# A change to a kernel

A Trainium2 kernel in raw Bass for eight cores. Each change is traced through the code before it is run; then its result is given, and at the end why.

## The inputs

From the reference program:

~~~python
D_MODEL = 1024
BATCH = 1
SEQ = 1024
DEPTH = 1
N_HEADS_A = 16
N_KV_A = 2
HEAD_DIM_A = 64
GROUP_A = N_HEADS_A // N_KV_A
CMP_BLOCK = 32
CMP_STRIDE = 16
CMP_HIDDEN = 128
SEL_BLOCK = 64
SEL_TOPK = 16
WINDOW = 512
Q_BLOCK = 128
N_HEADS_R = 4
KEY_DIM_R = 128
VAL_DIM_R = 256
RET_CHUNK = 128
D_FF = ((8 * D_MODEL + 767) // 768) * 256
ROPE_THETA = 10000.0
EPS = 1e-6
NEG = -1e30
BIG = 1e9
W_Q_A = N_HEADS_A * HEAD_DIM_A
W_KV_A = 3 * 2 * N_KV_A * HEAD_DIM_A
W_G_A = 3 * N_HEADS_A
W_Q_R = N_HEADS_R * KEY_DIM_R
W_K_R = N_HEADS_R * KEY_DIM_R
W_V_R = N_HEADS_R * VAL_DIM_R
W_G_R = N_HEADS_R * VAL_DIM_R
W_MERGE = 2 * D_MODEL
IN_WIDTHS = (W_Q_A, W_KV_A, W_G_A, W_Q_R, W_K_R, W_V_R, W_G_R, W_MERGE)
IN_SPLITS = tuple(int(v) for v in np.cumsum(IN_WIDTHS)[:-1])
N_IN = sum(IN_WIDTHS)
kernel_name = "nsa_retention_gated_hybrid_block"
_drawn_inputs = setup_inputs
def setup_inputs(seed: int = 0) -> dict:
    key = jax.random.key(seed)
    ks = jax.random.split(key, 20)
    f32 = jnp.float32
    L = DEPTH
    nrm = lambda k, shape, s: jax.random.normal(k, shape, f32) * s
    gain = lambda k: 1.0 + 0.1 * jax.random.normal(k, (L, D_MODEL), f32)
    cmp_in = CMP_BLOCK * HEAD_DIM_A
    return {
        "x": jax.random.normal(ks[0], (BATCH, SEQ, D_MODEL), f32),
        "g_pre_mix": gain(ks[1]),
        "w_in": nrm(ks[2], (L, D_MODEL, N_IN), D_MODEL ** -0.5),
        "cmp_pos_k": nrm(ks[3], (L, CMP_BLOCK, HEAD_DIM_A), 0.1),
        "cmp_w1_k": nrm(ks[4], (L, cmp_in, CMP_HIDDEN), cmp_in ** -0.5),
        "cmp_w2_k": nrm(ks[5], (L, CMP_HIDDEN, HEAD_DIM_A), CMP_HIDDEN ** -0.5),
        "cmp_pos_v": nrm(ks[6], (L, CMP_BLOCK, HEAD_DIM_A), 0.1),
        "cmp_w1_v": nrm(ks[7], (L, cmp_in, CMP_HIDDEN), cmp_in ** -0.5),
        "cmp_w2_v": nrm(ks[8], (L, CMP_HIDDEN, HEAD_DIM_A), CMP_HIDDEN ** -0.5),
        "w_branch_a": nrm(ks[9], (L, N_HEADS_A * HEAD_DIM_A, D_MODEL), (N_HEADS_A * HEAD_DIM_A) ** -0.5),
        "w_branch_b": nrm(ks[10], (L, N_HEADS_R * VAL_DIM_R, D_MODEL), (N_HEADS_R * VAL_DIM_R) ** -0.5),
        "w_out": nrm(ks[11], (L, D_MODEL, D_MODEL), D_MODEL ** -0.5),
        "g_post_mix": gain(ks[12]),
        "g_pre_ffn": gain(ks[13]),
        "w_ffn_gate": nrm(ks[14], (L, D_MODEL, D_FF), D_MODEL ** -0.5),
        "w_ffn_up": nrm(ks[15], (L, D_MODEL, D_FF), D_MODEL ** -0.5),
        "w_ffn_down": nrm(ks[16], (L, D_FF, D_MODEL), D_FF ** -0.5),
        "g_post_ffn": gain(ks[17]),
    }
def setup_inputs(seed=0):
    import zlib
    import numpy as np
    out = dict(_drawn_inputs(seed))
    spreads = {}
    factors = {'cmp_pos_k': 8.0}
    for name, (base, spread) in spreads.items():
        noise = np.random.default_rng([zlib.crc32(name.encode()), seed]).standard_normal(out[name].shape)
        drawn = base * np.exp(spread * noise) if base else spread * noise
        out[name] = __import__('jax').numpy.asarray(drawn.astype(out[name].dtype))
    for name, factor in factors.items():
        out[name] = (out[name] * factor).astype(out[name].dtype)
    return out
~~~

## The kernel

This version passes the check below. Parts that the changes do not touch are left out, as marked.

~~~python
from contextlib import ExitStack
import concourse.bass as bass
from concourse import mybir
F32 = mybir.dt.float32
FR = mybir.dt.float32r
ALU = mybir.AluOpType
ACT = mybir.ActivationFunctionType
AX = mybir.AxisListType
P = 128
CORES = 8
S = 1024
D = 1024
KC = D // P
CH = S // P
OWN = CH - 1
WIN0 = OWN - 4
NWIN = CH - WIN0
# ... lines 18 to 20 left out
HEADS = 16
NCMP = 63
CPITCH = NCMP + 3
RH = 4
DV = 256
FF = 2816
FCH = FF // 256
EPS = 1e-6
ATT_SCALE = DH ** -0.5
PV_GROUPS = 2 * HEADS
BLOCK = 2048
B_KV, B_KR, B_KW, B_QA, B_GATE, B_QR, B_VR, B_FILL = 0, 2, 4, 5, 9, 10, 12, 16
FILLERS = ("gate",) * 2 + ("merge",) * 4 + ("b",) * 2
N_FILL, FIRST_B = len(FILLERS), FILLERS.index("b")
B_WA = B_FILL + 2 * N_FILL
B_WO, B_FFN = B_WA + 4, B_WA + 8
GATE_UP = [(B_FFN, B_FFN + 2), (B_FFN + 1, B_FFN + 3), (B_FFN + 4, B_FFN + 5)]
GATE_UP += [(B_FFN + 6 + 3 * j, B_FFN + 7 + 3 * j) for j in range(FCH - 3)]
DOWN = [B_FFN + 8 + 3 * j for j in range(FCH - 3)] + [B_FFN + 3 * FCH - 3 + j for j in range(3)]
NB = B_FFN + 3 * FCH
B_W1 = NB
ATT_SPLITS = range(B_FILL + 4, B_WA + 3)
POOL_SPLITS = [B_FILL + 1, B_FILL + 2, B_FILL + 3, *ATT_SPLITS]
WHOLE = (B_WO, B_WO + 1)
# ... lines 45 to 59 stand in the diff
N_MASK = 2 * P + DH
C_W2K, C_W2V = C_MASK + N_MASK, C_MASK + N_MASK + P
C_POS = C_W2V + DH
C_ROPEA, C_ROPER = C_POS + 32, C_POS + 32 + 96
C_DEC = C_ROPER + 192
N_CONST = C_DEC + RH * P
def layer(nc, xt_d, x_d, w_d, const_d, rope_d, pad_d, gain_d, out_d):
    with ExitStack() as ctx:
        def sem(name):
            return ctx.enter_context(nc.semaphore(name))
        def tile(scope, name, shape, dt=F32):
            return scope.enter_context(nc.sbuf_tensor(name, [P, *shape], dt))
        def weight_slots(scope, name, n):
# ... lines 73 to 81 stand in the diff
        qscale = tile(ctx, "query_scale", [RH])
        aqscale = tile(ctx, "att_query_scale", [1])
        tot = tile(ctx, "row_stats", [16])
        bst, mv, lnv = tile(ctx, "ret_bn", [RH, 6]), tile(ctx, "ret_mean_var", [RH, 2]), tile(ctx, "ret_ln", [3, RH])
        ps = ctx.enter_context(nc.psum_tensor("ps", [P, 8, HALF], F32))
        ident = const[:, C_ID:C_ID + P]
        scb = ExitStack()
# ... lines 89 to 105 stand in the diff
        xr = tile(sc1, "x_rows", [2, D])
        xsh = tile(sc1, "x_rows_hi", [D], FR)
        xsl = tile(sc1, "x_rows_lo", [D], FR)
        kph = tile(sc1, "ret_k_hi", [2, RH * P], FR)
        kpl = tile(sc1, "ret_k_lo", [2, RH * P], FR)
        kev = tile(sc1, "ret_k_even", [RH * P])
        rt = tile(sc1, "rope_part", [RH * P])
        rope = tile(sc1, "rope_tables", [CH, 288])
        junk1 = tile(sc1, "x_squares", [D])
        sc1.close()
        sc2 = ExitStack()
        sc2a = ExitStack()
        w1 = [tile(sc2a, f"cmp_w1_{c}", [BLOCK]) for c in "kv"]
        sc2a.close()
        mlog = tile(sc2, "merge_gates", [2 * D])
        pth = [tile(sc2, "probs_T_hi_even", [2, HALF], FR)]
        ret = tile(sc2, "ret_y", [RH, DV])
        kk = tile(sc2, "sel_k_hi_twice", [KV, S], FR)
        kkw = tile(sc2, "win_cmp_k_hi_twice", [KV, NWIN * P + DH], FR)
        klo = tile(sc2, "sel_k_lo_pad", [KV, S], FR)
        klw = tile(sc2, "win_cmp_k_lo_pad", [KV, NWIN * P + DH], FR)
        kch, kcl = kkw[:, :, NWIN * P:], klw[:, :, NWIN * P:]
        maskr = tile(sc2, "masks_r", [N_MASK], FR)
        identr = tile(sc2, "ident_r", [P], FR)
        gates = tile(sc2, "gates", [3 * HEADS])
        sc2b = ExitStack()
        kcs = tile(sc2b, "cmp_in_k", [KV, 16 * CPITCH])
        vcs = tile(sc2b, "cmp_in_v", [KV, 16 * CPITCH])
        qrow = tile(sc2b, "q_rows", [D])
        qt = tile(sc2b, "q_rope_part", [HALF])
        qrr = tile(sc2b, "ret_q_rows", [RH * P])
        GH = tile(sc2b, "ret_state_pre_hi", [KC, P], FR)
        GL = tile(sc2b, "ret_state_pre_lo", [KC, P], FR)
# ... lines 139 to 145 left out
        sc2b.close()
        sc3 = ExitStack()
        q2 = tile(sc3, "q_hi_lo", [HEADS, P], FR)
        Ps = tile(sc3, "probs_sel", [3, S])
        ya, yb, yT = (tile(sc3, n, [P]) for n in ("att_y_near", "att_y_far", "att_y_T"))
        q1 = tile(sc3, "q_hi_one", [4, P], FR)
        Pw = tile(sc3, "probs_win_cmp", [3, NWIN * P + DH])
        pth.append(tile(sc3, "probs_T_hi_odd", [2, HALF], FR))
# ... lines 154 to 166 stand in the diff
        glog = tile(scg, "ret_gate", [D])
        scg.close()
# ... lines 169 to 179 stand in the diff
        sc4a.close()
        sg = tile(sc4, "silu_gate", [2, 256])
        hd = tile(sc4, "ffn_hidden", [2, 256])
        hth = tile(sc4, "ffn_hidden_T_hi", [2, 256], FR)
        htl = tile(sc4, "ffn_hidden_T_lo", [2, 256], FR)
        xown = tile(sc4, "x_own", [D])
        xg = tile(sc4, "x_own_gained", [D])
# ... lines 187 to 192 stand in the diff
        first_loaded, first_hi, first_lo = sem("first_half_loaded"), sem("first_half_hi"), sem("first_half_lo")
        def place_of(b):
            return FIRST.index(b) if b < len(FIRST) else b
        w1_loaded = [sem("cmp_w1_k_loaded"), sem("cmp_w1_v_loaded")]
        block_hi, block_hi_dve = sem("block_hi"), sem("block_hi_dve")
        block_lo, block_lo_pool = sem("block_lo"), sem("block_lo_pool")
        multiplied = sem("blocks_multiplied")
        gains_loaded, consts_loaded, rope_loaded = sem("gains_loaded"), sem("consts_loaded"), sem("rope_loaded")
        pads_loaded, late_loaded = sem("pads_loaded"), sem("late_rows_loaded")
        mid_loaded, end_loaded = sem("post_mix_gain_loaded"), sem("post_ffn_gain_loaded")
        block = ctx.enter_context(nc.Block())
# ... lines 204 to 210 stand in the diff
        def n_mult(b):
            return b - 4
        def load_sp(sp, b):
            before = earlier(b)
            if before is not None and before < 5:
# ... lines 216 to 237 stand in the diff
            if b in DVE_HI:
                engine.wait_ge(block_hi_dve, DVE_HI.index(b) + 1)
            else:
                engine.wait_ge(block_hi, sum(e not in DVE_HI and e not in WHOLE for e in range(place_of(b) + 1)))
        def split_pool(pool, b):
            wait_hi(pool, b)
            hi, lo = split_of(b)
            nc.gpsimd.tensor_tensor(lo, raw_of(b), hi.bitcast(F32), ALU.subtract).then_inc(block_lo_pool, 1)
        def half_split_pool(pool, b, half):
            if half == 0:
                wait_hi(pool, b)
            at = slice(half * BLOCK // 2, (half + 1) * BLOCK // 2)
            hi, lo = split_of(b)
            done = nc.gpsimd.tensor_tensor(lo[:, at], raw_of(b)[:, at], hi[:, at].bitcast(F32), ALU.subtract)
            if half == 1:
                done.then_inc(block_lo_pool, 1)
        def wait_split(pe, b):
            if b in POOL_SPLITS:
                pe.wait_ge(block_lo_pool, POOL_SPLITS.index(b) + 1)
            else:
                pe.wait_ge(block_lo, sum(e not in POOL_SPLITS and e not in WHOLE for e in range(place_of(b) + 1)))
        def split_dve(dve, b):
            wait_hi(dve, b)
            hi, lo = split_of(b)
            nc.vector.tensor_tensor(lo, raw_of(b), hi.bitcast(F32), ALU.subtract).then_inc(block_lo, 1)
        def matmul3(out, xh_, xl_, wh_, wl_, first, last):
            nc.tensor.matmul(out, xh_, wh_, start=first, stop=False)
            nc.tensor.matmul(out, xl_, wh_, start=False, stop=False)
            return nc.tensor.matmul(out, xh_, wl_, start=False, stop=last)
        def project_pe(pe, out, xh, xl, b, n, per, k0=0, k1=KC, wait=True, count=True):
            for k in range(k0, k1):
# ... lines 269 to 271 left out
                elif wait and r == 0:
                    wait_split(pe, blk)
                hi, lo = split_of(blk)
                at = slice(r * n, (r + 1) * n)
                mm = matmul3(out, xh[:, k, :], xl[:, k, :], hi[:, at], lo[:, at], k == 0, k == KC - 1)
                if count and r == per - 1:
                    mm.then_inc(multiplied, 1)
# ... lines 279 to 291 left out
        XH, XL = x_of(OWN)
# ... lines 293 to 341 left out
        def x_sq_act(act, c):
# ... lines 343 to 345 left out
            nc.scalar.activation(junk1[:], xr[:, c % 2, :], ACT.Square, accum_out=ss[:, c:c + 1]).then_inc(x_sq, 1)
        def x_rms_act(act, c):
            act.wait_ge(x_ms, c + 1)
            nc.scalar.activation(rms[:, c:c + 1], ms[:, c:c + 1], ACT.Sqrt).then_inc(x_rms, 1)
# ... lines 350 to 365 left out
        def keys_out_act(act, c):
# ... lines 367 to 370 left out
            for h in range(RH):
                at = slice(h * P, (h + 1) * P)
                nc.scalar.activation(key_rows(c)[:, at], ps[:, 3 + c % 2, at], ACT.Copy,
                                     scale=kscale[:, c, h:h + 1]).then_inc(kr_out, 1)
        def stage1_act(act):
# ... lines 376 to 380 left out
            nc.scalar.activation(split_of(b)[0][:, 0:BLOCK // 2], raw_of(b)[:, 0:BLOCK // 2], ACT.Copy).then_inc(first_hi, 1)
            x_hi_act(act, 1, first=True)
            act.wait_ge(raw_loaded[SLOT[b]], 16)
            nc.scalar.activation(split_of(b)[0][:, BLOCK // 2:], raw_of(b)[:, BLOCK // 2:], ACT.Copy).then_inc(block_hi, 1)
# ... lines 385 to 398 left out
            for c in range(1, CH):
# ... lines 400 to 407 left out
                if c >= WIN0:
                    act.wait_ge(kw_done, c - WIN0 + 1)
                    nc.scalar.activation(wrows[:, :, c - WIN0, :], ps[:, 2, 0:2 * P].rearrange("p (a n) -> p a n", a=2), ACT.Copy,
                                         scale=rstd[:, c:c + 1]).then_inc(kw_out, 1)
# ... lines 412 to 421 left out
        def x_mean_dve(dve, c):
            col = slice(c, c + 1)
            dve.wait_ge(x_sq, c + 1)
            nc.vector.tensor_scalar(ms[:, col], ss[:, col], 1.0 / D, EPS, ALU.mult, ALU.add).then_inc(x_ms, 1)
        def x_scale_dve(dve, c):
            col = slice(c, c + 1)
            dve.wait_ge(x_rms, c + 1)
            nc.vector.reciprocal(rstd[:, col], rms[:, col]).then_inc(x_rstd, 1)
# ... lines 430 to 434 left out
            else:
                nc.vector.tensor_scalar(kscale[:, c, :], decay, rstd[:, col], None, ALU.mult).then_inc(x_ks, 1)
                nc.vector.tensor_scalar(aqscale[:], rstd[:, col], ATT_SCALE, None, ALU.mult).then_inc(aq_scale, 1)
        def state_dve(dve, c):
            for f in range(KC):
# ... lines 440 to 442 left out
                if c == 0:
                    nc.vector.tensor_scalar(G[:, f, :], ps[:, 5 + i % 3, :], g, None, ALU.mult).then_inc(g_added, 1)
                else:
                    dve.wait_ge(g_added, i - KC + 1)
                    nc.vector.scalar_tensor_tensor(out=G[:, f, :], in0=ps[:, 5 + i % 3, :], scalar=g, in1=G[:, f, :],
                                                   op0=ALU.mult, op1=ALU.add).then_inc(g_added, 1)
# ... lines 449 to 454 left out
        def stage1_dve(dve):
            def first_block(at, hi_done, lo_done):
                dve.wait_ge(hi_done, 1)
                raw, (hi, lo) = raw_of(FIRST[0]), split_of(FIRST[0])
                nc.vector.tensor_tensor(lo[:, at], raw[:, at], hi[:, at].bitcast(F32), ALU.subtract).then_inc(lo_done, 1)
# ... lines 460 to 487 left out
        def rope_pool(pool, x, part, table, heads, half, done):
# ... lines 489 to 493 left out
            tt(p4[:, :, 0, :], x4[:, :, 1, :], of(2), ALU.mult).then_inc(rope_step, 1)
            tt(p4[:, :, 1, :], x4[:, :, 0, :], of(1), ALU.mult).then_inc(rope_step, 1)
# ... lines 496 to 499 left out
            tt(x3, x3, cos, ALU.mult).then_inc(rope_step, 1)
            steps[0] += 1
            pool.wait_ge(rope_step, steps[0])
            tt(x, x, part, ALU.add).then_inc(done, 1)
        def x_gain_pool(pool, c, first=False):
# ... lines 505 to 510 left out
            nc.gpsimd.tensor_tensor(xt[:, c % 2, k], xt[:, c % 2, k], g, ALU.mult).then_inc(x_gain, 1)
# ... lines 512 to 540 left out
        def stage1_sp(sp):
            def x_turned(c, k, loaded):
                sp.dma_start(xt[:, c % 2, k], xt_d[c, :, k.start * P:k.stop * P].rearrange("p (k n) -> p k n", n=P)).then_inc(loaded, 16)
            def x_rows(c):
                sp.dma_start(xr[:, c % 2, :], x_d[c * P:(c + 1) * P, :]).then_inc(xr_loaded[c % 2], 16)
            sp.dma_start(const[:, 0:C_ID], const_d[:, 0:C_ID]).then_inc(gains_loaded, 16)
            b = FIRST[0]
            for c in range(2):
                at = slice(c * BLOCK // 2, (c + 1) * BLOCK // 2)
                x_turned(c, x_part(c, True), x_first_loaded[c])
                sp.dma_start(raw_of(b)[:, at], w_d[b, :, at]).then_inc(raw_loaded[SLOT[b]] if c else first_loaded, 16)
# ... lines 552 to 558 left out
            sp.dma_start(rope[:], rope_d).then_inc(rope_loaded, 16)
            sp.dma_start(const[:, C_ID:], const_d[:, C_ID:]).then_inc(consts_loaded, 16)
            for c in range(2, CH):
                sp.wait_ge(x_lo, x_n(c - 2))
                x_turned(c, x_part(c, False), xt_loaded[c % 2])
                sp.wait_ge(xs_lo, c - 1)
# ... lines 565 to 596 left out
        def values_pe(pe, h):
            if h == 0:
                pe.wait_ge(kr_out, RH * CH)
# ... lines 600 to 648 left out
        def stage2_pe(pe):
# ... lines 650 to 668 left out
            pe.wait_ge(kr_roped, CH)
# ... lines 670 to 703 left out
        def turned_keys_act(act, i):
            hi, _, at, w = turned_keys(i)
# ... lines 706 to 710 left out
        def turned_keys_dve(dve, i):
            hi, lo, at, w = turned_keys(i)
# ... lines 713 to 730 left out
        def state_split_act(act, h):
            if h >= 1:
                act.wait_ge(multiplied, n_mult(B_VR + h - 1))
# ... lines 734 to 739 left out
        def value_out_act(act, h):
            act.wait_ge(multiplied, n_mult(B_VR + h))
            if h >= 2:
                act.wait_ge(o_done, h - 1)
            nc.scalar.activation(vo[:, h % 2, :], ps[:, vr_bank(h), 0:DV], ACT.Copy, scale=rs_own).then_inc(vo_out, 1)
# ... lines 745 to 756 left out
        def stage2_act(act):
# ... lines 758 to 762 left out
            act.wait_ge(multiplied, n_mult(B_QA + 1))
            act.wait_ge(aq_scale, 1)
            nc.scalar.activation(qrow[:, 0:HALF], ps[:, 0, :], ACT.Copy, scale=aqscale[:]).then_inc(qa_out, 1)
            split_act(act, B_QR)
            act.wait_ge(multiplied, n_mult(B_QA + 3))
            nc.scalar.activation(qrow[:, HALF:D], ps[:, 1, :], ACT.Copy, scale=aqscale[:]).then_inc(qa_out, 1)
# ... lines 769 to 773 left out
            act.wait_ge(multiplied, n_mult(B_GATE))
            nc.scalar.activation(gates[:], ps[:, 2, 0:48], ACT.Copy, scale=rs_own).then_inc(gate_out, 1)
            state_split_act(act, 0)
            act.wait_ge(multiplied, n_mult(B_QR + 1))
            act.wait_ge(q_scale, 1)
            for h in range(RH):
                at = slice(h * P, (h + 1) * P)
                nc.scalar.activation(qrr[:, at], ps[:, 3, at], ACT.Copy, scale=qscale[:, h:h + 1]).then_inc(qr_out, 1)
# ... lines 782 to 793 left out
            nc.scalar.activation(qdT[:, 0:256], ps[:, t_bank(T_Q), 0:256], ACT.Copy).then_inc(t_act, 1)
            turned_q_act(act, 0)
            split_act(act, B_VR + 3)
            turned_q_act(act, 1)
            value_out_act(act, 2)
# ... lines 799 to 805 stand in the diff
            nc.scalar.activation(kch[:, :, 0:NCMP], ps[:, CMP_BANK, 0:KV * NCMP].rearrange("p (v n) -> p v n", v=KV), ACT.Copy)\
                .then_inc(cmp_out, 1)
            nc.scalar.activation(vC[0:NCMP, :, 0:DH], ps[0:NCMP, CMP_BANK, 256:256 + P].rearrange("p (v n) -> p v n", v=KV),
                                 ACT.Copy).then_inc(cmp_out, 1)
            o_out_act(act, 0)
            o_out_act(act, 1)
            split_act(act, B_FILL + 2)
# ... lines 813 to 816 left out
            split_act(act, B_FILL + 3)
# ... lines 818 to 841 left out
        def stage2_dve(dve):
# ... lines 843 to 847 left out
            for t, x in enumerate((kcs, vcs)):
                pos = const[:, C_POS + 16 * t:C_POS + 16 * (t + 1)].rearrange("p (n r) -> p r n", n=2)
                for v in range(KV):
                    spare = x[0:64, v, :].rearrange("p (r e n) -> p r e n", e=2, n=CPITCH)[:, :, :, NCMP + 1:]
                    for e in range(2):
                        done = nc.vector.tensor_copy(spare[:, :, e, :], pos[64 * e:64 * e + 64])
# ... lines 854 to 857 left out
            dve.wait_ge(kr_roped, CH)
            nc.vector.tensor_scalar(qscale[:], const[:, C_DQ:C_DQ + RH], rs_own, None, ALU.mult).then_inc(q_scale, 1)
# ... lines 860 to 883 left out
            nc.vector.tensor_tensor(im[:], ps[:, INNER_BANK, :], const[:, C_DEC:C_DEC + RH * P], ALU.mult).then_inc(im_out, 1)
# ... lines 885 to 889 left out
            state_out_dve(dve, 2)
            state_split_dve(dve, 3)
            split_dve(dve, B_FILL)
            dve.wait_ge(cmp_mlp, 2)
# ... lines 894 to 907 stand in the diff
                                    kch[0:64, :, 0:NCMP].bitcast(F32), ALU.subtract).then_inc(cmp_lo, 1)
            nc.vector.tensor_tensor(vC[0:NCMP, :, DH:P], ps[0:NCMP, CMP_BANK, 256:256 + P].rearrange("p (v n) -> p v n", v=KV),
                                    vC[0:NCMP, :, 0:DH].bitcast(F32), ALU.subtract).then_inc(cmp_lo, 1)
            state_out_dve(dve, 3)
# ... lines 912 to 919 left out
        def norm_stats_dve(dve):
# ... lines 921 to 924 left out
            nc.vector.tensor_scalar(lnv[:, 0, :], mv[:, :, 1], EPS, None, ALU.add).then_inc(ln_ve, 1)
        def norm_dve(dve, h):
            if h == 0:
                dve.wait_ge(ln_std, 1)
                nc.vector.reciprocal(lnv[:, 2, :], lnv[:, 1, :]).then_inc(ln_rs, 1)
                dve.wait_ge(ln_rs, 1)
            nc.vector.tensor_scalar(ret[:, h, :], ret[:, h, :], mv[:, h, 0:1], lnv[:, 2, h:h + 1],
                                    ALU.subtract, ALU.mult).then_inc(ret_ln, 1)
        def norm_pool(pool):
# ... lines 934 to 936 left out
            nc.gpsimd.tensor_tensor(flat, flat, glog[:], ALU.mult).then_inc(r_y, 1)
        def stage2_pool(pool):
# ... lines 939 to 950 left out
            rope_pool(pool, qrow[:, HALF:D], qt[:], const[:, C_ROPEA:C_ROPEA + 96], 8, 32, q_roped)
# ... lines 952 to 961 left out
            for n, (x, v) in enumerate(((vs[:], vS), (wrows[:, 1], vW))):
# ... lines 963 to 965 left out
                nc.gpsimd.tensor_tensor(v[:, :, :, DH:P], x, v[:, :, :, 0:DH].bitcast(F32), ALU.subtract).then_inc(v_lo, 1)
        tq_done, q_hi, q_lo, q_set = sem("q_turned"), sem("q_hi"), sem("q_lo"), sem("q_rows_set")
        att_s, att_nm, att_exp = sem("att_scores"), sem("att_neg_max"), sem("att_exp")
        att_c, att_w, att_p = sem("att_weight_steps"), sem("att_weights"), sem("att_probs_weighted")
        att_t, pt_hi, pt_lo = sem("att_turned"), sem("probs_T_hi"), sem("probs_T_lo")
# ... lines 971 to 977 stand in the diff
        GROUPS = [[("sel", kb) for kb in range(4)], [("sel", kb) for kb in range(4, 8)],
                  [("win", kb) for kb in range(4)], [("win", 4), ("cmp", 5)]]
        STEPS = 4 * HEADS
        O_BANK, F_BANK, T_BANK = 6, 7, 4
# ... lines 982 to 989 left out
        for s_ in range(STEPS):
# ... lines 991 to 993 left out
            FILL_TO.append(last_ if taken_ or s_ == 0 else
# ... lines 995 to 997 left out
        SPLIT_AT = {b: BLOCK_AT[b - 4 - B_FILL] + 4 + (b == B_FILL + 5) for b in ATT_SPLITS}
# ... lines 999 to 1001 left out
        def scores_pe(pe, p, part):
            kv = p * KV // HEADS
# ... lines 1004 to 1009 left out
            edge, diag, last = maskr[:, 0:P], maskr[:, P:2 * P], maskr[:, P:N_MASK]
# ... lines 1011 to 1017 left out
            else:
                keys(ps[:, 2, :], kkw[:, kv, 0:HALF], klw[:, kv, 0:HALF], [(0, P, edge)])
                keys(ps[:, 3, 0:P + DH], kkw[:, kv, HALF:], klw[:, kv, HALF:], [(0, P + DH, last)]).then_inc(att_s, 1)
# ... lines 1021 to 1032 left out
        def pv_pe(pe, u):
# ... lines 1034 to 1047 left out
            mm.then_inc(pv_done, 1)
        def fill_pe(pe, m0, m1):
            for m in range(m0, m1):
# ... lines 1051 to 1057 left out
                hi, lo = turned[0] if FILLERS[j] == "b" else (XH, XL)
# ... lines 1059 to 1069 left out
        def stage3_pe(pe):
            pe.wait_ge(o_out, RH)
            pe.wait_ge(v_lo, 2)
# ... lines 1073 to 1082 left out
        def probs_act(act, s):
# ... lines 1084 to 1086 left out
            if u >= 2:
                act.wait_ge(pv_done, u - 1)
            if g == 3:
                if s >= 8:
                    act.wait_ge(y_sum, 2 * (s // 8) - 1)
                nc.scalar.activation(wsel[:, s % 2, :], ps[:, T_BANK + s % 2, 2 * P:3 * P], ACT.Copy).then_inc(w_sel, 1)
# ... lines 1093 to 1101 left out
        def exp_act(act, p, part):
            def exp(kind, out, src):
                b = BR[kind]
                nc.scalar.activation(out, src, ACT.Exp, bias=nm[:, p % 2, b:b + 1],
                                     accum_out=ls[:, p % 2, b:b + 1]).then_inc(att_exp, 1)
# ... lines 1107 to 1109 left out
            if p >= 2:
                act.wait_ge(att_w, 3 * (p - 2) + (1 if part == 0 else 3))
# ... lines 1112 to 1116 left out
        def fill_act(act, j):
            act.wait_ge(multiplied, n_mult(B_FILL + 2 * j + 1))
            if FILLERS[j] == "b":
                dst, scale = ret[:].rearrange("p h e -> p (h e)"), 1.0
            else:
                dst, scale = (glog if FILLERS[j] == "gate" else mlog)[:], rs_own
            at = j - FILLERS.index(FILLERS[j])
            nc.scalar.activation(dst[:, at * HALF:(at + 1) * HALF], ps[:, F_BANK, :], ACT.Copy, scale=scale).then_inc(fill_out, 1)
# ... lines 1125 to 1127 left out
        def pair_sum_dve(dve, pair):
            dve.wait_ge(pv_done, 4 * pair + 4)
# ... lines 1130 to 1141 left out
        def pair_add(engine, ops, pair):
            engine.wait_ge(y_sum, 2 * pair + 2)
            if pair >= 1:
                engine.wait_ge(y_hi, pair)
                engine.wait_ge(att_y, pair)
            ops.tensor_tensor(yT[:], ya[:], yb[:], ALU.add).then_inc(y_T, 1)
        def pair_lo(engine, ops, pair):
            engine.wait_ge(y_hi, pair + 1)
            hi, lo = turned[1]
            ops.tensor_tensor(lo[:, pair, :], yT[:], hi[:, pair, :].bitcast(F32), ALU.subtract).then_inc(att_y, 1)
        def stage3_act(act):
            for s in range(STEPS):
# ... lines 1154 to 1161 left out
                if s == NORM_AT:
                    act.wait_ge(ln_ve, 1)
                    nc.scalar.activation(lnv[:, 1, :], lnv[:, 0, :], ACT.Sqrt).then_inc(ln_std, 1)
# ... lines 1165 to 1185 left out
        def weights_dve(dve, p, part):
            i = p % 2
            branches = (1,) if part == 0 else (2, 0)
            for n, b in enumerate(branches):
                dve.wait_ge(att_exp, 3 * p + 1 + part + n)
                nc.vector.reciprocal(li[:, i, b:b + 1], ls[:, i, b:b + 1]).then_inc(att_c, 1)
            if p >= 4:
                dve.wait_ge(att_t, turned_by(p - 4, 1))
            for n, b in enumerate(branches):
                dve.wait_ge(att_c, 3 * p + 1 + part + n)
                nc.vector.tensor_scalar(rg[:, p % 4, b:b + 1], li[:, i, b:b + 1], 1e30, gates[:, 3 * p + b:3 * p + b + 1],
                                        ALU.min, ALU.mult).then_inc(att_w, 1)
        def weigh_pool(pool, p):
            pool.wait_ge(att_w, 3 * p + 3)
# ... lines 1200 to 1204 left out
        def stage3_pool(pool):
# ... lines 1206 to 1209 left out
            for s in range(STEPS):
                if s % 4 == 1 and s // 4 + 4 < HEADS:
# ... lines 1212 to 1223 left out
        def stage3_dve(dve):
# ... lines 1225 to 1244 left out
            pair_sum_dve(dve, HEADS // 2 - 1)
            pair_add(dve, nc.vector, HEADS // 2 - 1)
            pair_lo(dve, nc.vector, HEADS // 2 - 1)
        tr, tr_hi, tr_lo = sem("rows_turned"), sem("rows_T_hi"), sem("rows_T_lo")
        m_sig, b_out, a_out, mixed = sem("merge_sigmoid"), sem("branch_b_out"), sem("branch_a_out"), sem("mixed")
# ... lines 1250 to 1256 stand in the diff
        ROW_BANKS = (F_BANK, F_BANK, 0, 1, 0, 1)
        def rows_pe(pe, i, src):
            if i >= 1:
                pe.wait_ge(tr_lo, i if i < 3 else i - 1)
            for j in range(4):
# ... lines 1262 to 1268 left out
        TURNED = {"mix": (0, 1), "h": (1, 3)}
        def turned_of(i):
            hi, lo = turned[1 if i >= 4 else 0]
            at = (slice(None), slice(4 * (i % 2), 4 * (i % 2) + 4), slice(None))
            return hi[at], lo[at], ps[:, ROW_BANKS[i], :].rearrange("p (k n) -> p k n", k=4)
        def rows_act(act, i):
            hi, _, bank = turned_of(i)
            act.wait_ge(tr, i + 1)
            nc.scalar.activation(mixT[:] if i == 2 else hi, bank, ACT.Copy).then_inc(tr_hi, 1)
        def rows_dve(dve, i):
            hi, lo, bank = turned_of(i)
            dve.wait_ge(tr_hi, i + 1)
            nc.vector.tensor_tensor(lo, bank, hi.bitcast(F32), ALU.subtract).then_inc(tr_lo, 1)
        def rows_project_pe(pe, which, b, bank, half, k0=0, k1=4):
            if which == "att":
                pe.wait_ge(att_y, HEADS // 4 * (half + 1))
                hi, lo = turned[1]
            else:
                pe.wait_ge(tr_lo, TURNED[which][1] + half + 1)
                hi, lo = turned[TURNED[which][0]]
            project_pe(pe, ps[:, bank, :], hi, lo, b - half, HALF, 4, 4 * half + k0, 4 * half + k1)
        def mix_whole_pe(pe, b, bank):
            pe.wait_ge(tr_hi, 3)
            pe.wait_ge(raw_loaded[SLOT[b]], 16 * SLOT_USE[b])
# ... lines 1293 to 1295 left out
            mm.then_inc(multiplied, 1)
# ... lines 1297 to 1300 left out
        def ffn_down_pe(pe, j):
# ... lines 1302 to 1306 left out
            hi, lo = split_of(b)
# ... lines 1308 to 1314 left out
            mm.then_inc(multiplied, 1)
# ... lines 1316 to 1322 left out
        def stage4_pe(pe):
# ... lines 1324 to 1326 left out
            pe.wait_ge(att_exp, 3 * HEADS)
            pv_pe(pe, PV_GROUPS - 1)
            rows_project_pe(pe, "att", B_WA, 4, 0)
            rows_project_pe(pe, "att", B_WA + 1, 5, 0)
            rows_project_pe(pe, "att", B_WA + 2, 4, 1)
            rows_project_pe(pe, "att", B_WA + 3, 5, 1, 0, 3)
            turn_rows(2, mixed, mix)
            rows_project_pe(pe, "att", B_WA + 3, 5, 1, 3, 4)
            mix_whole_pe(pe, B_WO, 6)
            turn_rows(3, mixed, mix)
            mix_whole_pe(pe, B_WO + 1, 7)
            rows_project_pe(pe, "mix", B_WO + 2, 6, 1)
            rows_project_pe(pe, "mix", B_WO + 3, 7, 1)
            turn_rows(4, h_row, h2)
            rows_project_pe(pe, "h", B_FFN, gate_up_bank(0), 0)
            turn_rows(5, h_row, h2)
            rows_project_pe(pe, "h", B_FFN + 1, gate_up_bank(1), 0)
            rows_project_pe(pe, "h", B_FFN + 2, gate_up_bank(0), 1)
            rows_project_pe(pe, "h", B_FFN + 3, gate_up_bank(1), 1)
            for j in range(2, FCH):
                if j >= 3:
                    pe.wait_ge(f_hid, j - 2)
                for half in range(2):
                    rows_project_pe(pe, "h", GATE_UP[j][half], gate_up_bank(j), half)
# ... lines 1351 to 1353 left out
            for j in (FCH - 2, FCH - 1):
                ffn_turn_pe(pe, j)
                ffn_down_pe(pe, j - 1)
            ffn_down_pe(pe, FCH - 1)
        def sq_act(act, src, col, junk, done):
            nc.scalar.activation(junk, src, ACT.Square, accum_out=tot[:, col:col + 1]).then_inc(done, 1)
        def sqrt_ready_act(act):
# ... lines 1361 to 1367 stand in the diff
                for b in blocks:
                    split_act(act, b)
            pair_hi_act(act, HEADS // 2 - 1)
            splits(range(ATT_SPLITS.stop, B_WO))
            sqrt_ready_act(act)
            rows_act(act, 2)
            splits(range(B_WO + 2, B_FFN))
            rows_act(act, 3)
            splits(range(B_FFN, B_FFN + 2))
            for g in range(2):
                act.wait_ge(multiplied, n_mult(B_WO + 2 + g))
                sq_act(act, ps[:, 6 + g, :], g, junk4[:, g * HALF:(g + 1) * HALF], o_sq)
            root_act(act, 0, o_sq, o_ms, o_rms)
            split_act(act, B_FFN + 2)
            rows_act(act, 4)
            splits(range(B_FFN + 3, B_FFN + 5))
# ... lines 1384 to 1398 stand in the diff
                if j >= 2:
                    hidden_hi_act(act, j - 2)
            splits(range(NB - 2, NB))
            hidden_hi_act(act, FCH - 2)
            hidden_hi_act(act, FCH - 1)
            sqrt_ready_act(act)
            for g in range(2):
                act.wait_ge(*((first_out, 1) if g == 0 else (multiplied, n_mult(DOWN[-1]))))
                sq_act(act, ps[:, 6 + g, :], 10 + g, h2[:, g * HALF:(g + 1) * HALF], e_sq)
            root_act(act, 10, e_sq, e_ms, e_rms)
        def root_act(act, c, sq, m, r):
            act.wait_ge(m, 1)
            act.wait_ge(sq, 2)
            nc.scalar.activation(tot[:, c + 4:c + 5], tot[:, c + 1:c + 2], ACT.Sqrt, bias=tot[:, c + 3:c + 4], scale=1.0 / D)\
                .then_inc(r, 1)
        def hidden_hi_act(act, j):
            act.wait_ge(f_t, j + 1)
            if j >= 2:
                act.wait_ge(multiplied, n_mult(DOWN[j - 2]))
# ... lines 1418 to 1422 left out
        def half_mean_dve(dve, c, sq, m):
            dve.wait_ge(sq, 1)
            nc.vector.tensor_scalar(tot[:, c + 3:c + 4], tot[:, c:c + 1], 1.0 / D, EPS, ALU.mult, ALU.add).then_inc(m, 1)
        def rows_rstd_dve(dve, c, r, rs):
            dve.wait_ge(r, 1)
            nc.vector.reciprocal(tot[:, c + 5:c + 6], tot[:, c + 4:c + 5]).then_inc(rs, 1)
            dve.wait_ge(rs, 1)
        def stage4_dve(dve):
# ... lines 1431 to 1436 left out
            splits(range(ATT_SPLITS.stop, B_WO))
            dve.wait_ge(m_sig, 1)
            for g in range(2):
                dve.wait_ge(multiplied, n_mult(B_WA + 2 + g))
                nc.vector.tensor_tensor(ps[:, 4 + g, :], ps[:, 4 + g, :], mlog[:, half(g)], ALU.mult).then_inc(a_out, 1)
                dve.wait_ge(a_out, g + 1)
                dve.wait_ge(b_out, 1)
                nc.vector.tensor_tensor(mix[:, half(g)], ps[:, 4 + g, :], tb[:, half(g)], ALU.add).then_inc(mixed, 1)
            split_dve(dve, B_WO + 2)
            rows_dve(dve, 3)
            splits((B_WO + 3, B_FFN))
            half_mean_dve(dve, 0, o_sq, o_ms)
            dve.wait_ge(x_gained, 2)
            nc.vector.tensor_tensor(ps[:, 4, :], ps[:, 6, :], gain[:, 1, half(0)], ALU.mult).then_inc(o_gain, 1)
            rows_rstd_dve(dve, 0, o_rms, o_rs)
            dve.wait_ge(o_gain, 1)
            nc.vector.scalar_tensor_tensor(out=h2[:, half(0)], in0=ps[:, 4, :], scalar=tot[:, 5:6],
                                           in1=xg[:, half(0)], op0=ALU.mult, op1=ALU.add).then_inc(h_row, 1)
            nc.vector.scalar_tensor_tensor(out=ps[:, 5, :], in0=ps[:, 7, :], scalar=tot[:, 5:6],
                                           in1=gain[:, 1, half(1)], op0=ALU.mult, op1=ALU.mult).then_inc(o_nrm, 1)
            rows_dve(dve, 4)
            dve.wait_ge(o_nrm, 1)
            nc.vector.tensor_tensor(h2[:, half(1)], ps[:, 5, :], xg[:, half(1)], ALU.add).then_inc(h_row, 1)
            splits((B_FFN + 1, B_FFN + 2))
            for g in range(2):
                nc.vector.scalar_tensor_tensor(out=x2[:, half(g)], in0=ps[:, 6 + g, :], scalar=tot[:, 5:6],
                                               in1=gain[:, 0, half(g)], op0=ALU.mult, op1=ALU.mult).then_inc(o_nrm, 1)
            for g in range(2):
                dve.wait_ge(o_nrm, g + 2)
# ... lines 1466 to 1477 stand in the diff
                if j >= 2:
                    dve.wait_ge(f_t, j - 1)
                nc.vector.scalar_tensor_tensor(out=hd[:, j % 2, :], in0=ps[:, gate_up_bank(j), 256:512], scalar=tot[:, 9:10],
                                               in1=sg[:, j % 2, :], op0=ALU.mult, op1=ALU.mult).then_inc(f_hid, 1)
                if j >= 2:
                    hidden_lo_dve(dve, j - 2)
            for j in (FCH - 2, FCH - 1):
                split_dve(dve, NB - FCH + j)
                hidden_lo_dve(dve, j)
            for g in range(2):
# ... lines 1488 to 1491 left out
                nc.vector.tensor_tensor(y[:, half(g)], ps[:, 6 + g, :], gain[:, 2, half(g)], ALU.mult).then_inc(e_gain, 1)
            rows_rstd_dve(dve, 10, e_rms, e_rs)
            for g in range(2):
                dve.wait_ge(e_gain, g + 1)
                nc.vector.scalar_tensor_tensor(out=y[:, half(g)], in0=y[:, half(g)], scalar=tot[:, 15:16],
                                               in1=x2[:, half(g)], op0=ALU.mult, op1=ALU.add).then_inc(e_y, 1)
        def stage4_pool(pool):
            pool.wait_ge(m_sig, 1)
            pool.wait_ge(pv_done, PV_GROUPS)
            nc.gpsimd.tensor_tensor(tb[:], ret[:].rearrange("p h e -> p (h e)"), mlog[:, D:2 * D], ALU.mult).then_inc(b_out, 1)
            pool.dma_start(gain[:, 1, :], gain_d[:, 1, :]).then_inc(late_loaded, 16)
            pool.dma_start(xown[:], x_d[OWN * P:S, :]).then_inc(late_loaded, 16)
            pool.dma_start(gain[:, 0, :], gain_d[:, 0, :]).then_inc(mid_loaded, 16)
            pool.wait_ge(late_loaded, 32)
            nc.gpsimd.tensor_tensor(xg[:], xown[:], gain[:, 1, :], ALU.mult).then_inc(x_gained, 1)
            pool.wait_ge(x_gained, 1)
            pool.wait_ge(mid_loaded, 16)
            nc.gpsimd.tensor_tensor(gain[:, 1, :], gain[:, 1, :], gain[:, 0, :], ALU.mult).then_inc(x_gained, 1)
            pool.dma_start(gain[:, 2, :], gain_d[:, 2, :]).then_inc(end_loaded, 16)
        @block.sync
        def _(sp):
            stage1_sp(sp)
            for b in range(6, B_FILL):
                if b in (13, 15):
                    sp.wait_ge(multiplied, n_mult(B_QA))
# ... lines 1517 to 1523 stand in the diff
                sp.dma_start(out_d[:, g * HALF:(g + 1) * HALF], y[:, g * HALF:(g + 1) * HALF]).then_inc(stored, 16)
            sp.wait_ge(stored, 32)
        @block.gpsimd
        def _(pool):
# ... lines 1528 to 1532 left out
        def _(pe):
# ... lines 1534 to 1538 left out
        def _(act):
# ... lines 1540 to 1544 left out
        def _(dve):
# ... lines 1546 to 1549 left out
def kernel(**inputs):
# ... lines 1551 to 1559 left out
    def blocks_of(w, per):
        n = w.shape[1]
        b = w.reshape(-1, per, P, n).transpose(0, 2, 1, 3).reshape(-1, P, per * n)
        return [np.pad(v, ((0, 0), (0, BLOCK - per * n))) for v in b]
# ... lines 1564 to 1567 left out
    kc, vc, ks, vs, kw, vw = (wkv[:, i * P:(i + 1) * P] for i in range(6))
# ... lines 1569 to 1616 left out
    for core in range(CORES):
# ... lines 1618 to 1640 left out
    args = [nc.dram_tensor(n, v.shape, F32, kind="ExternalInput").ap() for n, v in maps[0].items()]
    args.append(nc.dram_tensor("out", (P, D), F32, kind="ExternalOutput").ap())
# ... lines 1643 to 1645 left out
~~~

## The check

Each version is built for the chip and then run in the instruction-level simulator with its race detector on. The run must end, and the outputs must be finite and agree with the reference within bounds. A version can fail by a data race, a semaphore race, a deadlock, NaN or inf, wrong values, a read of memory that it has not written, or a refusal by the build. The simulator fills memory that was never written with NaN and refuses most reads of bytes that still belong to an earlier tile. The race detector takes semaphore waits and drains, with what follows from them, as order. Queue order serves between TensorE's matmuls and transposes, except in the row-tile case below; on another engine it does not order a compute instruction's write after an earlier compute instruction's read, whatever the distance. It also counts as data races, when nothing orders them, two engines on one PSUM bank and 32-partition quadrant, reads included; two matmuls from different row tiles of one tiling mode into one bank and quadrant; and two Pool instructions in which different Q7 cores both read or both write the same 16 partitions, the cores being counted from each operand's start partition. A wait on an engine's compute instruction covers its earlier compute instructions. Most reads of SBUF or PSUM bytes last written under another tensor's name are refused, padding included.

## Change 1, to the kernel above

~~~diff
--- before.py
+++ after.py
@@ -45,15 +45,27 @@
 FIRST = [B_KR, B_KR + 1, B_KV, B_KV + 1]
 BLOCK_WIDTH = {b: KC * 48 if b == B_GATE else BLOCK for b in range(NB)}
 DVE_HI = list(ATT_SPLITS)[1::2]
-JOIN = {B_WO: 6, B_WO + 1: 7, B_WO + 2: 8}
+JOIN = {B_FILL + 2: 6, B_FILL + 5: 7, B_WO: 8, B_WO + 1: 9, B_WO + 2: 10, B_WO + 3: 11, B_FFN: 12}
 SLOT, _round = list(range(6)), [0, 1, 2, 3]
 for _b in range(6, NB):
     SLOT.append(JOIN[_b] if _b in JOIN else _round.pop(0))
     _round.append(SLOT[-1])
 SLOT_USE = [SLOT[:b + 1].count(SLOT[b]) for b in range(NB)]
+HI_JOIN = {B_FFN + 1: 6, B_FFN + 2: 7, B_FFN + 3: 8}
+HI_SLOT, _round = list(range(6)), [0, 1, 2, 3]
+for _b in range(6, NB):
+    if _b == B_FILL:
+        _round.remove(3)
+    if _b in WHOLE:
+        HI_SLOT.append(None)
+        continue
+    HI_SLOT.append(HI_JOIN[_b] if _b in HI_JOIN else _round.pop(0))
+    _round.append(HI_SLOT[-1])
 def earlier(b):
     found = [e for e in range(b) if SLOT[e] == SLOT[b]]
     return found[-1] if found else None
+def last_hi(slot, b):
+    return [e for e in range(b) if HI_SLOT[e] == slot][-1]
 C_GT, C_DK, C_DQ, C_VALID = 0, KC, KC + 4 * CH, KC + 4 * CH + 4
 C_ID = 48
 C_MASK = C_ID + P
@@ -73,9 +85,13 @@
             place = ExitStack()
             raw = tile(place, f"w_raw_{name}", [n, BLOCK])
             place.close()
-            return [(raw[:, i, :], lo[:, i, :], hi[:, i, :]) for lo in [tile(scope, f"w_lo_{name}", [n, BLOCK], FR)]
-                    for hi in [tile(scope, f"w_hi_{name}", [n, BLOCK], FR)] for i in range(n)]
-        slots = weight_slots(ctx, "ring", 4)
+            lo = tile(scope, f"w_lo_{name}", [n, BLOCK], FR)
+            return [(raw[:, i, :], lo[:, i, :]) for i in range(n)]
+        def hi_slots(scope, name, n):
+            hi = tile(scope, f"w_hi_{name}", [n, BLOCK], FR)
+            return [hi[:, i, :] for i in range(n)]
+        ring = weight_slots(ctx, "ring", 5)
+        his = hi_slots(ctx, "ring", 3) + [ring[4][1]]
         const = tile(ctx, "const_table", [N_CONST])
         ss, ms, rms, rstd = (tile(ctx, n, [CH]) for n in ("sum_sq", "mean_sq", "rms", "rstd"))
         kscale = tile(ctx, "key_scale", [CH, RH])
@@ -89,17 +105,15 @@
         G = tile(scb, "ret_state_pre", [KC, RH * P])
         xh1 = tile(scb, "x_T_hi_odd", [KC, P], FR)
         xl1 = tile(scb, "x_T_lo_odd", [KC, P], FR)
-        sck = ExitStack()
-        wsel, ysum = tile(sck, "sel_weight_T", [2, P]), tile(sck, "att_y_parts", [2 * P])
-        sck.close()
-        kodd = tile(scb, "ret_k_odd", [RH * P])
-        vs = tile(scb, "sel_v_rows", [CH, P])
         scv = ExitStack()
+        kodd = tile(scv, "ret_k_odd", [RH * P])
         vcr = tile(scv, "cmp_v_rows", [CH, P])
         rows = tile(scv, "k_rows", [CH, 2 * P])
         wrows = tile(scv, "win_kv_rows", [2, NWIN, P])
+        vs = tile(scv, "sel_v_rows", [CH, P])
         sc1 = ExitStack()
-        slots += weight_slots(sc1, "more", 2)
+        slots = ring[:4] + weight_slots(sc1, "more", 2)
+        his += hi_slots(sc1, "more", 2)
         xh0 = tile(sc1, "x_T_hi_even", [KC, P], FR)
         xl0 = tile(sc1, "x_T_lo_even", [KC, P], FR)
         xt = tile(sc1, "x_T_raw", [2, KC, P])
@@ -154,13 +168,16 @@
         ptl = [tile(sc3, f"probs_T_lo_{i}", [2, HALF], FR) for i in ("even", "odd")]
         nm, ls, li = (tile(sc3, n, [2, 3]) for n in ("neg_max", "row_sum", "row_sum_inv"))
         rg = tile(sc3, "row_weight", [4, 3])
+        wsel = tile(sc3, "sel_weight_T", [2, P])
         sc3.close()
         sc2.close()
         scv.close()
         sco = ExitStack()
+        ysum = tile(sco, "att_y_parts", [2 * P])
         vS = tile(sco, "sel_v_hi_lo", [CH, KV, P], FR)
         vW = tile(sco, "win_v_hi_lo", [NWIN, KV, P], FR)
         vC = tile(sco, "cmp_v_hi_lo", [KV, P], FR)
+        slots += [ring[4]] + weight_slots(sco, "spare", 1)
         sco.close()
         scb.close()
         scg = ExitStack()
@@ -169,11 +186,12 @@
         sc4 = ExitStack()
         turned = [(tile(sc4, f"rows_T_hi{i}", [KC, P], FR), tile(sc4, f"rows_T_lo{i}", [KC, P], FR)) for i in range(2)]
         slots += weight_slots(sc4, "late", 1)
-        gain = tile(sc4, "gain_rows", [3, D])
+        his += hi_slots(sc4, "late", 1)
         mixT = tile(sc4, "mix_T", [4, P])
-        tile(sc4, "left_free", [256])
-        tile(sc4, "gates_and_branches_in_place", [4 * D])
-        slots += weight_slots(sc4, "last", 2)
+        tile(sc4, "left_free", [1280])
+        tile(sc4, "w_spare_in_place", [BLOCK])
+        his += hi_slots(sc4, "gates_and_branches", 2)
+        slots += weight_slots(sc4, "last", 4)
         sc4a = ExitStack()
         tb = tile(sc4a, "branch_b_gated", [D])
         mix = tile(sc4a, "mix", [D])
@@ -187,6 +205,7 @@
         x2 = tile(sc4, "x_mid", [D])
         h2 = tile(sc4, "x_mid_gained", [D])
         y = tile(sc4, "out_rows", [D])
+        gain = tile(sc4, "gain_rows", [3, D])
         junk4 = y
         sc4.close()
         raw_loaded = [sem(f"raw_loaded{i}") for i in range(len(slots))]
@@ -204,7 +223,7 @@
         def raw_of(b):
             return slots[SLOT[b]][0][:, 0:BLOCK_WIDTH[b]]
         def split_of(b):
-            _, lo, hi = slots[SLOT[b]]
+            lo, hi = slots[SLOT[b]][1], his[HI_SLOT[b]]
             return hi[:, 0:BLOCK_WIDTH[b]], lo[:, 0:BLOCK_WIDTH[b]]
         kv_done, kr_done, kw_done = sem("kv_done"), sem("kr_done"), sem("kw_done")
         cmp_mlp, pv_done = sem("cmp_mlp"), sem("att_pv_done")
@@ -216,22 +235,36 @@
                 sp.wait_ge(*((kv_done, CH) if before < B_KR else (kr_done, CH)))
             elif before is not None:
                 sp.wait_ge(multiplied, n_mult(before))
-            if b == B_WO:
+            if b == B_FILL + 2:
+                sp.wait_ge(multiplied, n_mult(last_hi(3, B_FILL)))
+            elif b == B_FILL + 5:
+                sp.wait_ge(v_lo, 2)
+            elif b == B_WO:
                 sp.wait_ge(multiplied, n_mult(B_FILL + 2 * FIRST_B - 1))
             elif b in JOIN:
                 sp.wait_ge(att_s, 2 * HEADS)
             sp.dma_start(raw_of(b), w_d[b, :, 0:BLOCK_WIDTH[b]]).then_inc(raw_loaded[SLOT[b]], 16)
+        def wait_hi_free(engine, b):
+            if b == B_FFN + 1:
+                engine.wait_ge(pv_done, PV_GROUPS)
+            elif b in HI_JOIN:
+                engine.wait_ge(mixed, 2)
+            elif b >= B_FILL:
+                engine.wait_ge(multiplied, n_mult(last_hi(HI_SLOT[b], b)))
         def split_act(act, b):
+            wait_hi_free(act, b)
             act.wait_ge(raw_loaded[SLOT[b]], 16 * SLOT_USE[b])
             nc.scalar.activation(split_of(b)[0], raw_of(b), ACT.Copy).then_inc(block_hi, 1)
         def half_split_act(act, b, half):
             if half == 0:
+                wait_hi_free(act, b)
                 act.wait_ge(raw_loaded[SLOT[b]], 16 * SLOT_USE[b])
             at = slice(half * BLOCK // 2, (half + 1) * BLOCK // 2)
             done = nc.scalar.activation(split_of(b)[0][:, at], raw_of(b)[:, at], ACT.Copy)
             if half == 1:
                 done.then_inc(block_hi, 1)
         def hi_dve(dve, b):
+            wait_hi_free(dve, b)
             dve.wait_ge(raw_loaded[SLOT[b]], 16 * SLOT_USE[b])
             nc.vector.tensor_copy(split_of(b)[0], raw_of(b)).then_inc(block_hi_dve, 1)
         def wait_hi(engine, b):
@@ -799,7 +832,7 @@
             state_split_act(act, 3)
             split_act(act, B_FILL)
             hidden_act(act, 1)
-            nc.scalar.activation(gates[:], gates[:], ACT.Exp, scale=-1.0).then_inc(g_exp, 1)
+            nc.scalar.activation(gates[:], gates[:], ACT.Exp, scale=-1.0).then_inc(gate_steps, 1)
             split_act(act, B_FILL + 1)
             act.wait_ge(cmp_kv, 1)
             act.wait_ge(c2_set, 6)
@@ -894,14 +927,14 @@
             nc.vector.memset(q1[64:128].bitcast(F32), 0.0).then_inc(q_zero, 1)
             dve.wait_ge(q_zero, 1)
             nc.vector.memset(q1[64:65].bitcast(F32), 1.0).then_inc(q_one, 1)
-            dve.wait_ge(g_exp, 1)
-            nc.vector.tensor_scalar(gates[:], gates[:], 1.0, None, ALU.add).then_inc(g_one, 1)
-            dve.wait_ge(g_one, 1)
-            nc.vector.reciprocal(gates[:], gates[:]).then_inc(g_inv, 1)
-            dve.wait_ge(g_inv, 1)
+            dve.wait_ge(gate_steps, 1)
+            nc.vector.tensor_scalar(gates[:], gates[:], 1.0, None, ALU.add).then_inc(gate_steps, 1)
+            dve.wait_ge(gate_steps, 2)
+            nc.vector.reciprocal(gates[:], gates[:]).then_inc(gate_steps, 1)
+            dve.wait_ge(gate_steps, 3)
             nc.vector.tensor_scalar(gates[:, 0:48:3], gates[:, 0:48:3], const[:, C_VALID:C_VALID + 1], None, ALU.mult)\
-                .then_inc(g_ok, 1)
-            dve.wait_ge(g_ok, 1)
+                .then_inc(gate_steps, 1)
+            dve.wait_ge(gate_steps, 4)
             dve.wait_ge(cmp_out, 2)
             dve.wait_ge(pads_set, 3)
             nc.vector.tensor_tensor(kcl[0:64, :, 0:NCMP], ps[0:64, CMP_BANK, 0:KV * NCMP].rearrange("p (v n) -> p v n", v=KV),
@@ -971,7 +1004,7 @@
         w_sel, y_sum = sem("sel_weight_T"), sem("att_y_parts")
         y_T, y_hi, att_y = sem("att_y_T"), sem("att_y_T_hi"), sem("att_y_T_lo")
         v_hi, v_lo = sem("v_hi"), sem("v_lo")
-        g_exp, g_one, g_inv, g_ok = sem("gate_exp"), sem("gate_one"), sem("gate_sigmoid"), sem("gate_valid")
+        gate_steps = sem("gate_exp_one_sigmoid_valid")
         fill_out, r_silu, r_y = sem("fill_out"), sem("ret_silu"), sem("ret_y_done")
         q_zero, q_one = sem("q_zeros_set"), sem("q_ones_set")
         BR = {"cmp": 0, "sel": 1, "win": 2}
@@ -1250,7 +1283,7 @@
         o_sq, o_ms, o_rms, o_rs = sem("o_sq"), sem("o_ms"), sem("o_rms"), sem("o_rstd")
         o_gain, o_nrm, x_mid, h_row = sem("o_gained"), sem("o_normed"), sem("x_mid_done"), sem("h_rows")
         sqrt_ready, x_gained = sem("sqrt_ready"), sem("x_own_gained")
-        h_sq, h_ms, h_rms, h_rs = sem("h_sq"), sem("h_ms"), sem("h_rms"), sem("h_rstd")
+        h_steps = sem("x_mid_sq_ms_rms_rstd")
         f_silu, f_hid, f_t, f_hi, f_lo = sem("f_silu"), sem("f_hidden"), sem("f_turned"), sem("f_hi"), sem("f_lo")
         e_sq, e_ms, e_rms, e_rs = sem("e_sq"), sem("e_ms"), sem("e_rms"), sem("e_rstd")
         first_out, e_gain, e_y, stored = sem("first_half_out"), sem("e_gained"), sem("e_y"), sem("out_stored")
@@ -1361,7 +1394,7 @@
             nc.scalar.activation(tot[:, 15:16], const[:, C_VALID:C_VALID + 1], ACT.Sqrt).then_inc(sqrt_ready, 1)
         def ffn_splits(j):
             def until(i):
-                return min(GATE_UP[i][1] + 5, NB - 3) if i < FCH - 1 else NB - 2
+                return min(GATE_UP[i][1] + 4, NB - 3) if i < FCH - 1 else NB - 2
             return range(until(j - 1) if j else B_FFN + 6, until(j))
         def stage4_act(act):
             def splits(blocks):
@@ -1384,15 +1417,15 @@
             rows_act(act, 5)
             act.wait_ge(x_mid, 2)
             act.wait_ge(o_sq, 2)
-            nc.scalar.activation(junk4[:], x2[:], ACT.Square, accum_out=tot[:, 6:7]).then_inc(h_sq, 1)
-            act.wait_ge(h_ms, 1)
-            nc.scalar.activation(tot[:, 8:9], tot[:, 7:8], ACT.Sqrt).then_inc(h_rms, 1)
+            nc.scalar.activation(junk4[:], x2[:], ACT.Square, accum_out=tot[:, 6:7]).then_inc(h_steps, 1)
+            act.wait_ge(h_steps, 2)
+            nc.scalar.activation(tot[:, 8:9], tot[:, 7:8], ACT.Sqrt).then_inc(h_steps, 1)
             split_act(act, B_FFN + 5)
             for j in range(FCH):
                 splits(ffn_splits(j))
                 act.wait_ge(multiplied, n_mult(GATE_UP[j][1]))
                 if j == 0:
-                    act.wait_ge(h_rs, 1)
+                    act.wait_ge(h_steps, 4)
                 if j >= 2:
                     act.wait_ge(f_hid, j - 1)
                 nc.scalar.activation(sg[:, j % 2, :], ps[:, gate_up_bank(j), 0:256], ACT.Silu, scale=tot[:, 9:10]).then_inc(f_silu, 1)
@@ -1466,12 +1499,12 @@
                 nc.vector.tensor_tensor(x2[:, half(g)], x2[:, half(g)], xown[:, half(g)], ALU.add).then_inc(x_mid, 1)
             rows_dve(dve, 5)
             split_dve(dve, B_FFN + 3)
-            dve.wait_ge(h_sq, 1)
-            nc.vector.tensor_scalar(tot[:, 7:8], tot[:, 6:7], 1.0 / D, EPS, ALU.mult, ALU.add).then_inc(h_ms, 1)
-            dve.wait_ge(h_rms, 1)
-            nc.vector.reciprocal(tot[:, 9:10], tot[:, 8:9]).then_inc(h_rs, 1)
+            dve.wait_ge(h_steps, 1)
+            nc.vector.tensor_scalar(tot[:, 7:8], tot[:, 6:7], 1.0 / D, EPS, ALU.mult, ALU.add).then_inc(h_steps, 1)
+            dve.wait_ge(h_steps, 3)
+            nc.vector.reciprocal(tot[:, 9:10], tot[:, 8:9]).then_inc(h_steps, 1)
             splits(range(B_FFN + 4, B_FFN + 6))
-            dve.wait_ge(h_rs, 1)
+            dve.wait_ge(h_steps, 4)
             for j in range(FCH):
                 splits(ffn_splits(j))
                 dve.wait_ge(f_silu, j + 1)
@@ -1517,7 +1550,7 @@
                     t = (b - 13) // 2
                     sp.dma_start(w1[t][:], w_d[B_W1 + t]).then_inc(w1_loaded[t], 16)
                 load_sp(sp, b)
-            for b in (*range(B_FILL, B_WA), B_WO, *range(B_WA, B_WA + 3), B_WO + 1, B_WO + 2, B_WA + 3, *range(B_WO + 3, NB)):
+            for b in (*range(B_FILL, B_WA + 1), B_WO, *range(B_WA + 1, B_WO), *range(B_WO + 1, NB)):
                 load_sp(sp, b)
             for g in range(2):
                 sp.wait_ge(e_y, g + 1)
~~~

### Trace

**1. Hunks in order.**
- Tables: `JOIN` now names slots 6 to 12. A new `HI_SLOT`/`HI_JOIN` separates hi buffers from raw/lo slots, and `last_hi` is added.
- Buffers: the ring has 5 raw/lo and 3 hi; the fourth hi is `ring[4][1]`.
- `scv`: `kodd` and `vs` move in. `wsel` moves to `sc3` and `ysum` to `sco`. `sco` gains a "spare" slot.
- `sc4`: `gain` moves last, `left_free` is 1280, a `w_spare_in_place` pad appears, hi buffers lie over the gates and branches, and "last" has 4 slots.
- `split_of`: lo comes from the slot, hi from `his`.
- `load_sp`: new waits for blocks 18 and 21. `wait_hi_free` is added before the hi writes.
- Gate semaphores merge into `gate_steps`, and the `h_*` ones into `h_steps`.
- `ffn_splits` uses +4 instead of +5. The SP load order changes.

**2. Tables by hand.** B_FILL=16, B_WA=32, B_WO=36, B_FFN=40, NB=73.
- SLOT: 16:2, 17:3, 18:6, 19:0, 20:1, 21:7, 22:2, 23:3, 24:6 … 33:7, 34:2, 35:3, 36:8, 37:9, 38:10, 39:11, 40:12, 41:6. `slots` has 4+2+2+1+4=13 entries, so index 12 exists.
- HI_SLOT: 9:3, 13:3, then 3 is removed; 16:2, 17:0, 18:1, 19:2, 20:0 … 35:0, 38:1, 39:2, 40:0, 41:6, 42:7, 43:8, 44:1. `his` has 4+2+1+2=9 entries. The indices close.

**3. Is `ring[4][1]` both a hi and a lo at once?** Its last hi user is block 13. Block 18's load waits `n_mult(last_hi(3, B_FILL))`, which is block 13 multiplied. This closes.

**4. Merged counters.** `gate_steps`: ACT gives 1, then DVE waits 1, gives 2, waits 2, gives 3, waits 3, gives 4. `h_steps`: ACT 1, DVE 2, ACT 3 after `wait_ge(h_steps, 2)`, DVE 4 after waiting for 3. Each wait admits one increment only, so no semaphore race arises.

**5. Layout, in bytes from the base of `scb`.** G 16384, xh1 and xl1 8192, so `scv` starts at 24576. It holds 2048+4096+8192+5120+4096=23552, so `sc2` starts at 48128. `sco`: 1024+8192+5120+1024+8192=23552, the same; the spare slot is 39936–48128.
- `sc4`: turned to 16384, late lo to 24576, late hi to 32768, mixT to 34816, left_free to 39936, spare pad to 48128, two hi buffers to 64512, then "last": slot 9 to 72704, 10 to 80896, 11 to 89088, 12 to 97280.
- `sc2`: mlog to 56320, pth to 60416, ret to 64512, kk to 72704, kkw to 78336, klo to 86528, klw to 92160, maskr to 93440, identr to 93952, `gates` to 94144, then q2 in `sc3`.

The spare pad matches the spare slot exactly, which supports this arithmetic.

**6. Space.** The ring is 65536 and the fixed tables about 6656, so the base is about 72192. `sc4` ends near 97280+8192+20480+12288=138240, total 210432. `sc3` ends near 94144+45824+160=140128, total 212320. The Trainium skill's SBUF page gives about 208 KiB usable, 212992. Both fit, `sc3` by under 1 KiB. `sc2b` has left-out tiles, but its base and printed tiles did not change.

**7. Late hi buffers.** Block 41 writes over ysum and vS. It waits `pv_done`, and ACT has already run `rows_act(3)`, which follows `mixed` and so the DVE's pair sums. Blocks 42 and 43 write over mlog, pth and ret: `mixed` 2 follows `b_out` and the DVE's reads of mlog. Both close. The moved `gain` lies over the end of Pw, pth odd and ptl; Pool's loads follow `pv_done`. That closes too.

**8. Block 21 into the spare slot.** It overwrites wrows and vs. `v_lo` 2 covers Pool's reads of vs and wrows[1]. The key half, wrows[0], is read by transposes whose lines are left out, as are the waits before vS is written over kodd's second half. Neither is decided here.

**9. Do the four "last" slots overwrite anything still read after the scores?** The guard is `sp.wait_ge(att_s, 2 * HEADS)`, for blocks 37 to 40. Slots 9 to 11 cover kk, kkw, klo and klw, which are operands of the scores on PE; `att_s` 32 covers those. Slot 12 is 89088–97280 and covers the rest of klw, maskr, identr, `gates` at 93952–94144, and the first q2 heads.

Who reads `gates` last? `weights_dve`: `nc.vector.tensor_scalar(rg[:, p % 4, b:b + 1], li[:, i, b:b + 1], 1e30, gates[:, 3 * p + b:3 * p + b + 1], ...)`. For p=15, part 1, it reads columns 46 and 47 as branches 2, and 45 as branch 0 (b=1 in part 0 is column 46; b=2 is 47). It first waits `att_exp` 3·15+1+1=47 and up. Those exps consume the scores that `att_s` 32 announces. So these reads come after the event that releases the load, not before.

**10. Correction and further test.** The columns are: part 0 reads 46; part 1 reads 47 and 45. The finding stands. Does SP hold anything later? Block 40 has `earlier(40)` None. SP's preceding waits are multiplied for blocks 26, 27, 28 and 29 (loads 32 to 35), then `att_s` for 37 to 39. Block 29 is a fill inside the attention; the step is set by left-out lines, but `SPLIT_AT` needs block 30's step plus 4 to lie within 64 steps, so block 29 likely falls before head 15's own steps. It does not wait for head 15's weights. No printed wait connects SP to `att_w` 48.

In the old layout this region was a hi buffer, written by `split_act` only after `rows_act(2)`, past all DVE weights. Now a DMA writes it right after the last score. The check takes only semaphore waits and drains, with what follows from them, as order for a DMA against a compute engine. DVE's read of `gates` and this write are unordered.

**11. Hi waits in stages 2 and 3.** `split_act(B_FILL + 3)` now waits for block 16 to be multiplied, while ACT is still in stage 2. Whether PE reaches that fill without later ACT work rests on left-out lines. In stage 3 each hi waits for block b−3, with step numbers also left out. A deadlock is possible but not shown.

**12. Weighing.** The race on `gates` between block 40's load and head 15's weights holds on every schedule, by the printed waits. Had the DMA landed first, it could instead show as a refused read under another tensor's name, or as wrong weights. The detector should name the missing order first. A stall from step 11 is the second risk. The forecast is a data race.

Verdict before the run: it fails with a data race (chance of passing: 14 in 100).

### Result

The version failed with a data race.

~~~text
RaceCondition: Single-core race (core 0)
WRITE(w_raw_last) without proper synchronization with prior op READ(gates) which is DVE instruction #415, but this WRITE is only synchronized with DVE instructions through #411. The current op is SDMA packets on HWDGE queue of SP (qSPDynamicHW) engines 0,1,2,3,4,5,6,7,8,9,10,11,12,13,14,15 (#64 on engine 0).
Prior Instruction I-5441 : DVE TensorScalarPtr wait:S[att_weight_steps]>=44 out=[dt.float32@row_weight_set+8:[[12, 128], [1, 1]]] in=[dt.float32@row_sum_inv_set+2:[[6, 128], [1, 1]], 1000000000000000000000000000000, dt.float32@gates_set+44:[[48, 128], [1, 1]]] op0=AluOpType.min reverse0=False op1=AluOpType.mult reverse1=False apply_transpose=False is_tensor_scalar_addr=False is_scalar_tensor_tensor=False is_tensor_tensor_scan=False negate_second_output=False  update:S[att_weights]++1
Current Instruction I-165 :  SP DMACopy wait:S[att_scores]>=32 out=[dt.float32@w_raw_last_set+6144:[[8192, 128], [1, 2048]]] in=[dt.float32@weights_set+10485760:[[2048, 128], [1, 2048]]] queue=qSPDynamicHW mode=Copy oob_is_err=True cce_op=AluOpType.bypass single_packet=False ant_dge_precooked=True  update:S[raw_loaded12]+=16
Prior Instruction Traceback:
  File 
~~~

## Trying a fix

Steps 9 and 10 found it. `raw_loaded12` is block 40's load. The reader takes column 44 of `gates` after `att_weight_steps` 44: head 14, branch 2, so head 14's late weights are exposed besides head 15's. The load needs `att_w` 48; slots 9 to 11 miss `gates`.

~~~diff
--- before.py
+++ after.py
@@ -242,4 +242,6 @@
             elif b == B_WO:
                 sp.wait_ge(multiplied, n_mult(B_FILL + 2 * FIRST_B - 1))
+            elif b == B_FFN:
+                sp.wait_ge(att_w, 3 * HEADS)
             elif b in JOIN:
                 sp.wait_ge(att_s, 2 * HEADS)
~~~

Each head adds three to `att_w`, so 48 is its total and follows the last read of `gates`. SP has already waited for `att_s` 32 at block 37, which covers the keys, masks and queries. Those weights need only blocks loaded earlier, so no cycle appears. No space or semaphore is added. A second overlap in the new stage 4 layout, or a stall among the hi waits, could have been hidden behind this fault. Chance of passing: 80 in 100.

The patched version passed the check.

The run confirms that waiting for all 48 weights removes the reported race and builds no deadlock in the simulator; the patched version was not run on a chip. It cures the fault with no spare order for block 40's own load, since the last of these counts is the last read of `gates`. Block 40's load, and SP's loads behind it, can no longer overlap head 15's weights. The forecast's claim that those weights need only earlier-loaded blocks leaned on left-out lines.

## Why change 1 failed

The rule is the one of the check: a DMA's write is ordered against an earlier read by a compute engine only by semaphore waits and drains, with what follows from them. A count on the scores orders their operands, and says nothing of the weights made from them. Before the change these bytes lay under a hi buffer, which ACT wrote only after `rows_act(act, 2)`. On a chip, weight bytes landing early could replace gate values that DVE had yet to read (not run).

The trace in hindsight. Step 9 decided it: it laid slot 12 over `gates` and found the release on `att_s` too early for `weights_dve`. Its list of columns gave column 46 to part 1 as well; step 10 put that right. The pair followed was head 15's, while the message names an earlier read by head 14 under the same missing wait.

Step 10's placing of block 29 before head 15's steps leaned on the left-out making of `BLOCK_AT`, so it was an inference; the message, and not that placing, shows that SP's waits leave the order out. Step 8 rested on left-out transposes and step 11 on left-out fill steps. The patched version keeps block 21's load and the hi waits, so neither doubt is a fault in the simulator, and step 6's narrow space sum fits the build. That pass settles nothing for a chip.

To carry over. When a raw load slot moves over an earlier stage's tiles, list the last reader of every tile in its byte range, small ones such as gate rows included. Check that the load's wait covers each of them and not only the largest tiles' reader.
